# A change to a kernel

A Trainium2 kernel in Tile for eight cores. Each change is traced through the code before it is run; then its result is given, and at the end why.

## The inputs

From the reference program:

~~~python
D_MODEL = 1024
BATCH = 1
SEQ = 512
DEPTH = 1
HEAD_DIM = 64
MOBA_HEADS = D_MODEL // (2 * HEAD_DIM)
DIFF_HEADS = D_MODEL // (4 * HEAD_DIM)
MOBA_WIDTH = MOBA_HEADS * HEAD_DIM
DIFF_QK_WIDTH = DIFF_HEADS * 2 * HEAD_DIM
DIFF_V_DIM = 2 * HEAD_DIM
DIFF_WIDTH = DIFF_HEADS * DIFF_V_DIM
MIX_WIDTH = MOBA_WIDTH + DIFF_WIDTH
IN_PROJ_WIDTH = 3 * MOBA_WIDTH + 2 * DIFF_QK_WIDTH + DIFF_WIDTH
MOBA_BLOCK = 256
MOBA_TOPK = 3
MOBA_QCHUNK = 32
DENSE_QBLOCK = 128
FFN_HIDDEN = ((8 * D_MODEL + 3 * 256 - 1) // (3 * 256)) * 256
ROPE_THETA = 10000.0
RMS_EPS = 1e-6
kernel_name = "hymba_moba_diffattn_swiglu"
_drawn_inputs = setup_float32
def setup_float32(seed: int = 0) -> dict:
    key = jax.random.key(0)
    ks = jax.random.split(key, 17)
    f32 = jnp.float32
    def nrm(k, shape, scale):
        return jax.random.normal(k, shape, f32) * scale
    def gain(k, shape):
        return 1.0 + 0.02 * jax.random.normal(k, shape, f32)
    L = DEPTH
    return {
        "x": jax.random.normal(ks[0], (BATCH, SEQ, D_MODEL), f32),
        "attn_norm": gain(ks[1], (L, D_MODEL)),
        "w_in": nrm(ks[2], (L, D_MODEL, IN_PROJ_WIDTH), D_MODEL ** -0.5),
        "moba_q_norm": gain(ks[3], (L, HEAD_DIM)),
        "moba_k_norm": gain(ks[4], (L, HEAD_DIM)),
        "diff_q_norm": gain(ks[5], (L, HEAD_DIM)),
        "diff_k_norm": gain(ks[6], (L, HEAD_DIM)),
        "lambda_q1": nrm(ks[7], (L, HEAD_DIM), 0.1),
        "lambda_k1": nrm(ks[8], (L, HEAD_DIM), 0.1),
        "lambda_q2": nrm(ks[9], (L, HEAD_DIM), 0.1),
        "lambda_k2": nrm(ks[10], (L, HEAD_DIM), 0.1),
        "diff_subln": gain(ks[11], (L, DIFF_V_DIM)),
        "w_out": nrm(ks[12], (L, MIX_WIDTH, D_MODEL), MIX_WIDTH ** -0.5),
        "ffn_norm": gain(ks[13], (L, D_MODEL)),
        "w_gate": nrm(ks[14], (L, D_MODEL, FFN_HIDDEN), D_MODEL ** -0.5),
        "w_up": nrm(ks[15], (L, D_MODEL, FFN_HIDDEN), D_MODEL ** -0.5),
        "w_down": nrm(ks[16], (L, FFN_HIDDEN, D_MODEL), FFN_HIDDEN ** -0.5),
    }
def setup_float32(seed=0):
    import zlib
    import numpy as np
    out = dict(_drawn_inputs(seed))
    spreads = {}
    factors = {'attn_norm': 2.757,
     'moba_q_norm': 8.0,
     'moba_k_norm': 8.0,
     'diff_q_norm': 4.857,
     'diff_k_norm': 4.754,
     'lambda_k1': 2.926,
     'lambda_q2': 7.528,
     'lambda_k2': 8.0,
     'diff_subln': 4.741,
     'ffn_norm': 4.152}
    for name, (base, spread) in spreads.items():
        noise = np.random.default_rng([zlib.crc32(name.encode()), seed]).standard_normal(out[name].shape)
        drawn = base * np.exp(spread * noise) if base else spread * noise
        out[name] = __import__('jax').numpy.asarray(drawn.astype(out[name].dtype))
    for name, factor in factors.items():
        out[name] = (out[name] * factor).astype(out[name].dtype)
    return out
def setup_inputs():
    return {k: jnp.asarray(v).astype(jnp.bfloat16) for k, v in setup_float32(0).items()}
~~~

## The kernel

This version passes the check below.

~~~python
import math
import ml_dtypes
import numpy as np
import concourse.bass as bass
from concourse import mybir
from concourse.kernels.custom_comms.operand import get_peer_info
from concourse.libnrt import ArmIdentity
BF = mybir.dt.bfloat16
F16 = mybir.dt.float16
F32 = mybir.dt.float32
ACT = mybir.ActivationFunctionType
ALU = mybir.AluOpType
AX = mybir.AxisListType
P = 128
EPS = 1e-6
GROUPS = [list(range(8))]
HALF = 1408
CHUNKS = [(0, 512), (512, 512), (1024, 384)]
ORDER = """
xp30:pe xp10:pe ssq0:act vaT:pe xp20:pe ga:dve xp00:pe xp21:pe xp11:pe xp31:pe xe02:dve ssqs:act xe01:act xp01:pe
xsT:pe xe00:act vqT:pe mse0:dve xe03:dve vsT:pe ssq1:act gs:dve projq0:pe gb:dve epsd0:pool projk0:pe cpq0:act xsE:dve
mse1:dve rot0q0:dve a2ax:pool epsd1:pool gotx:net sqq0:act sqk0:act pe1q0:pe pe1k0:pe lnq0:act rot1q0:dve cpk0:act
lnk0:act exq0:act ssqr:dve rot0k0:dve pe2q0:pe projk1:pe rot1k0:dve mse2:dve sqk1:act rs1:pool exk0:act mse3:dve
cpk1:act lam0:pool epsd2:pool epsd3:pool projq1:pe rs3:pool lam1:dve out1q0:dve cpq1:act pe2k0:pe pe1k1:pe sqq1:act
out0q0:dve rot1k1:dve rot0q1:dve outk0:dve v0:pe pe1q1:pe rot1q1:dve lam2:act S00:pe rot0k1:dve S10:pe rs0:pool
lnk1:act S11:pe M10:dve pe2k1:pe S01:pe exk1:act M11:dve outk1:dve lnq1:act pe2q1:pe ve0:act v1:pe exq1:act rs2:pool
M00:dve out1q1:dve E11:act out0q1:dve E00:act E10:act S12:pe lam3:pool S13:pe T11:pe M01:dve M12:dve S03:pe M13:dve
ve1:act M03:dve R11:dve E01:act E12:act v2:pe ve2:dve E13:act C11:dve T12:pe E03:act v3:pe T13:pe ve3:act T10:pe
R12:dve V11:pe C12:dve V12:pe C10:act R10:dve R03:dve C13:dve O11:dve S02:pe R13:dve V10:pe O12:act lam4:pool V13:pe
T00:pe D11:pool vbT:pe O10:act D12:pool M02:dve T01:pe T03:pe D10:dve R01:dve O13:act D13:dve E02:act T02:pe a2a1:pool
C01:dve C03:dve gf:dve C00:act V03:pe V00:pe R00:dve V01:pe C02:dve R02:dve O01:dve O03:dve zx0:pe D01:dve V02:pe
O00:act got1:net D03:pool D00:dve O02:act D02:dve cb1:dve a2a0:pool cb0:dve dsq2:dve dsq3:act got0:net zx1:pe dsq0:dve
dsq1:act warm:pe dmn:dve drs:act dn1:act dn3:dve dn0:dve mT:pe warm2:pe dn2:act dT:pe mE:dve opm1:pe opm0:pe dE:dve
opd0:pe silu:act hE0:dve opd1:pe g0a:pe sq20:act x2E0:dve sq21:act ss2:pe hE2:dve g0b:pe ssl:dve x2E1:dve swap:pool
"""
def input_shard_spec():
    return {
        "w_out": (None, None, "hbm"),
        "w_gate": (None, None, "hbm"),
        "w_up": (None, None, "hbm"),
        "w_down": (None, "hbm", None),
    }
def _tables():
    pos = np.arange(512, dtype=np.float64)
    inv = 1.0 / (10000.0 ** (np.arange(0, 64, 2) / 64.0))
    ang = inv[:, None] * pos[None, :]
    cos = np.tile(np.cos(ang), (4, 1))
    sin = np.tile(np.sin(ang), (4, 1))
    t16 = np.concatenate([cos[:, :256], sin[:, :256], cos[:, 256:], sin[:, 256:]], axis=1).astype(np.float16)
    perm = np.zeros((P, P))
    for b in range(2):
        for i in range(32):
            perm[b * 64 + 32 + i, b * 64 + i] = -1.0
            perm[b * 64 + i, b * 64 + 32 + i] = 1.0
    ones = np.ones((P, P))
    blk = np.zeros((P, P))
    blk[:64, :64] = 1.0 / 64
    blk[64:, 64:] = 1.0 / 64
    i = np.arange(P)
    mq = np.where(i[None, :] > i[:, None], -1e30, 0.0)
    tb = np.concatenate([ones, blk, perm, mq], axis=1).astype(ml_dtypes.bfloat16)
    sel = np.zeros((2, 2, P, P))
    for h in range(2):
        sel[h, h] = np.eye(P)
    sel = sel.transpose(2, 0, 1, 3).reshape(P, 4 * P).astype(ml_dtypes.bfloat16)
    return t16, tb, np.eye(P).astype(ml_dtypes.bfloat16), sel
class _Plan:
    def __init__(self):
        self.ops = {}
        self.then = {}
        self.insts = {}
    def add(self, name, eng, deps, fn, alloc=None, uses=()):
        self.ops[name] = dict(eng=eng if isinstance(eng, dict) else {eng[0]: eng[1]}, deps=list(deps), fn=fn,
                              alloc=alloc, uses=([alloc] if alloc else []) + list(uses))
    def arrive(self, name, t):
        self.ops[name] = dict(at=t, deps=[])
    def run(self, order):
        for item in order.split():
            name, eng = item.split(":")
            self.insts[name] = self.ops[name]["fn"](eng)
            for issue in self.then.get(name, ()):
                issue()
def _after(tc, inst, *deps):
    for d in deps:
        tc.add_manual_dep(
            inst.ins, d.ins.name,
            mybir.DependencyInfo(mybir.DependencyClass.Sync, mybir.DependencyReason.DATA), reason="order of loads")
def kernel(tc, ins, outs):
    nc = tc.nc
    with tc.manual_schedule():
        _body(tc, nc, ins, outs)
def _body(tc, nc, ins, outs):
    x = ins["x"][0]
    out = outs[0][0]
    t16_np, tb_np, id_np, sel_np = _tables()
    t16_d = nc.inline_tensor(t16_np, name="t16")
    tb_d = nc.inline_tensor(tb_np, name="tb")
    id_d = nc.inline_tensor(id_np, name="idt")
    sel_d = nc.inline_tensor(sel_np, name="sel")
    with (
        tc.sbuf_pool(name="wts", bufs=1) as wp,
        tc.sbuf_pool(name="acts", bufs=1) as ap_,
        tc.sbuf_pool(name="work", bufs=3) as wk,
        tc.psum_pool(name="ps", bufs=8) as pp,
    ):
        def bank(name, dt=F32):
            return pp.tile([P, 2048 // (4 if dt == F32 else 2)], dt, name=name, tag="bank")
        idt = wp.tile([P, P], BF, name="idt")
        ident = idt[:]
        xt = [ap_.tile([P, 1024], BF, name=f"x{t}") for t in range(2)]
        xs = ap_.tile([P, 256], BF, name="xs")
        nc.scalar.dma_start(out=idt[:], in_=id_d[:, :])
        nc.scalar.dma_start(out=xt[1][:], in_=x[P:2 * P, :])
        nc.scalar.preload_act_table_set("natural_log_exp_and_others")
        nc.sync.dma_start(out=xt[0][:], in_=x[0:P, :])
        va = wp.tile([8, P], BF, name="va")
        nc.gpsimd.dma_start(out=va[:], in_=ins["attn_norm"][0].rearrange("(k p) -> k p", p=P))
        dummy = wp.tile([P, 512], BF, name="dummy")
        nc.vector.memset(dummy[:], 0.0)
        pid = nc.sync.partition_id()
        off64 = nc.sync.snap(pid * 64)
        srow = nc.sync.snap((pid // 4) * 128 + 256)
        scol = nc.sync.snap((pid % 4) * 256)
        vs = wp.tile([2, P], BF, name="vs")
        apid = nc.scalar.partition_id()
        acol = nc.scalar.snap((apid % 4) * 256)
        nc.scalar.dma_start(out=vs[:], in_=ins["attn_norm"][0][bass.ds(acol, 256)].rearrange("(k p) -> k p", p=P))
        nc.sync.dma_start(out=xs[:], in_=x[bass.ds(srow, P), bass.ds(scol, 256)])
        w3 = ins["w_in"][0].rearrange("(k p) e -> p k e", p=P)
        wraw = wp.tile([P, 8, 448], BF, name="wraw")
        def load_w(dst, seg):
            return nc.sync.dma_start(out=wraw[:, :, dst:dst + 64], in_=w3[:, :, seg * 512:(seg + 1) * 512][:, :, bass.ds(off64, 64)])
        t16 = wp.tile([P, 2, 2, 256], F16, name="t16")
        tb = wp.tile([P, 4, P], BF, name="tb")
        for dst, seg in ((0, 0), (64, 3), (128, 1), (192, 4)):
            load_w(dst, seg)
        vq = wp.tile([2, P], BF, name="vq")
        nc.gpsimd.dma_start(out=vq[0:1, 0:64], in_=ins["moba_q_norm"][0:1, :])
        nc.gpsimd.dma_start(out=vq[0:1, 64:128], in_=ins["diff_q_norm"][0:1, :])
        nc.gpsimd.dma_start(out=vq[1:2, 0:64], in_=ins["moba_k_norm"][0:1, :])
        nc.gpsimd.dma_start(out=vq[1:2, 64:128], in_=ins["diff_k_norm"][0:1, :])
        nc.sync.dma_start(out=t16[:, 0], in_=t16_d[:, 0:512].rearrange("p (a b) -> p a b", a=2))
        nc.sync.dma_start(out=tb[:].rearrange("p a b -> p (a b)"), in_=tb_d[:, :])
        ones, blk, perm, mq = (tb[:, i, :] for i in range(4))
        vb = wp.tile([5, P], BF, name="vb")
        lv = wp.tile([P, 4, 64], BF, name="lv")
        nc.sync.dma_start(out=vb[4:5, :], in_=ins["diff_subln"][0:1, :])
        for i, nm in enumerate(("lambda_q1", "lambda_k1", "lambda_q2", "lambda_k2")):
            nc.sync.dma_start(out=lv[:, i, :], in_=ins[nm][0:1, :].broadcast_to([P, 64]))
        xr = ap_.tile([P, 512], BF, name="xr")
        sel = wp.tile([P, 2, P], BF, name="sel")
        wo = wp.tile([P, 8, 512], BF, name="wo")
        wo_d = ins["w_out"][0].rearrange("(k p) e -> p k e", p=P)
        wg = wp.tile([P, 8, HALF], BF, name="wg")
        wu = wp.tile([P, 8, HALF], BF, name="wu")
        wd = wp.tile([P, 11, 1024], BF, name="wd")
        wd_d = ins["w_down"][0].rearrange("(k p) e -> p k e", p=P)
        off128 = nc.sync.snap((pid // 2) * 128)
        mine = nc.sync.snap((pid % 2) * 512)
        other = nc.sync.snap(512 - (pid % 2) * 512)
        selo = nc.sync.snap((pid % 2) * 256)
        def late_loads(first):
            ld = load_w(256, 2)
            _after(tc, ld, *first)
            nc.sync.dma_start(out=wraw[:, :, 320:448], in_=w3[:, :, 2560:3072][:, :, bass.ds(off128, 128)])
            nc.sync.dma_start(out=t16[:, 1], in_=t16_d[:, 512:1024].rearrange("p (a b) -> p a b", a=2))
            nc.sync.dma_start(out=vb[0:4, :], in_=ins["ffn_norm"][0][bass.ds(mine, 512)].rearrange("(k p) -> k p", p=P))
            nc.sync.dma_start(out=xr[:], in_=x[bass.ds(off128, P), bass.ds(mine, 512)])
            nc.sync.dma_start(out=sel[:].rearrange("p a b -> p (a b)"), in_=sel_d[:, bass.ds(selo, 256)])
            for k in (4, 0):
                nc.sync.dma_start(out=wo[:, k:k + 4, :], in_=wo_d[:, k:k + 4, :])
            gu_load(0, 0, 0)
            gu_load(0, 0, 1)
            gu_load(1, 0, 0)
        def gu_load(c, half, i):
            lo, n = CHUNKS[c]
            src = ins[("w_gate", "w_up")[i]][0][bass.ds(other if half else mine, 512), lo:lo + n]
            return nc.sync.dma_start(out=(wg, wu)[i][:, 4 * half:4 * half + 4, lo:lo + n], in_=src.rearrange("(k p) e -> p k e", p=P))
        def wd_load(k0, k1, lo, n):
            return nc.sync.dma_start(out=wd[:, k0:k1, lo:lo + n], in_=wd_d[:, k0:k1, lo:lo + n])
        vt = ap_.tile([P, 4, 192], BF, name="vt")
        qz = [ap_.tile([P, 512], F16, name=f"qz{m}") for m in range(2)]
        nc.vector.memset(qz[0][64:128, :], 0.0)
        nc.vector.memset(qz[1][0:64, :], 0.0)
        mh = wp.tile([P, 4], F32, name="mh")
        nc.vector.memset(mh[:], -0.5)
        pw = bank("pw")
        for i in range(5):
            nc.tensor.matmul(pw[:], lhsT=dummy[:, 0:P], rhs=dummy[:], start=True, stop=True)
        PIECES = [(0, 256), (256, 256), (512, 256), (768, 128), (896, 128)]
        DIRECT = 3
        ya = [wo[:, :, 0:256], wo[:, :, 256:512], wraw[:, :, 0:256]]
        ya += [ap_.tile([P, 8, n], BF, name=f"ya{i}")[:] for i, (lo, n) in enumerate(PIECES) if i >= DIRECT]
        STORES = [(0, 2), (2, 3), (3, 5)]
        rx = ap_.tile([P, 8, 256], F16, name="rx")
        rq8 = ap_.tile([P, 8, 1], F32, name="rq8")
        rom = ap_.tile([P, 8, 64], BF, name="rom")
        rod = ap_.tile([P, 8, 128], BF, name="rod")
        hTr = ap_.tile([P, 4, P], BF, name="hTr")
        ssr = ap_.tile([P, 1], F32, name="ssr")
        arms = [ArmIdentity(k, n=128) for k in range(128)]
        place = {a.logical: a.pa for a in arms}
        opened = tc.collective(replica_groups=GROUPS, shared_outs=[rx[:], rq8[:], rom[:], rod[:], hTr[:], ssr[:]], sems=5)
        cc = opened.__enter__()
        plan = _Plan()
        add = plan.add
        B = {}
        for nm, t in (("x0", 2.85), ("x1", 3.8), ("xs", 4.0), ("vs", 4.9), ("wq", 5.4), ("wk", 6.9), ("t16a", 7.3), ("tb", 7.7), ("fifo", 6.7),
                      ("wv", 10.9), ("t16b", 11.4), ("va", 3.1), ("vq", 4.8), ("vb", 11.4), ("lv", 8.2), ("xr", 12.5)):
            plan.arrive(nm, t)
        def E(e):
            return nc.vector if e == "dve" else nc.gpsimd
        def scaled(e, dst, src, s):
            if e == "act":
                return nc.scalar.activation(dst, src, ACT.Copy, scale=s)
            return nc.vector.tensor_scalar(out=dst, in0=src, scalar1=s, scalar2=None, op0=ALU.mult)
        def take(name, dt=F32):
            B[name] = bank(name.split(".")[0], dt)
            return B[name]
        ga = wp.tile([P, 8], F32, name="ga")
        add("vaT", ("pe", 0.05), ["va"], lambda e: nc.tensor.transpose(take("pv", BF)[:, 0:8], va[:], ident[0:8, 0:8]), alloc="pv")
        add("ga", ("dve", 0.07), ["vaT"], lambda e: nc.vector.tensor_scalar(
            out=ga[:], in0=B["pv"][:, 0:8], scalar1=1.0 / 16, scalar2=None, op0=ALU.mult), uses=["pv"])
        gb = wp.tile([P, 2], F32, name="gb")
        def f_gb(e):
            nc.vector.tensor_scalar(out=gb[:, 0:1], in0=B["pgb"][:, 0:1], scalar1=0.125, scalar2=None, op0=ALU.mult)
            nc.vector.tensor_copy(gb[:, 1:2], B["pgb"][:, 1:2])
        add("vqT", ("pe", 0.05), ["vq"], lambda e: nc.tensor.transpose(take("pgb", BF)[:, 0:2], vq[:], ident[0:2, 0:2]), alloc="pgb")
        add("gb", ("dve", 0.14), ["vqT"], f_gb, uses=["pgb"])
        gf = wp.tile([P, 5], F32, name="gf")
        def f_gf(e):
            nc.vector.tensor_copy(gf[:, 0:4], B["pgf"][:, 0:4])
            nc.vector.tensor_scalar(out=gf[:, 4:5], in0=B["pgf"][:, 4:5], scalar1=0.8, scalar2=None, op0=ALU.mult)
        add("vbT", ("pe", 0.05), ["vb"], lambda e: nc.tensor.transpose(take("pgf", BF)[:, 0:5], vb[:], ident[0:5, 0:5]), alloc="pgf")
        add("gf", ("dve", 0.14), ["vbT"], f_gf, uses=["pgf"])
        gsub = gf[:, 4:5]
        xT = ap_.tile([P, 8, 256], F16, name="xT")
        xsend = ap_.tile([P, 256], F16, name="xsend")
        qsend = ap_.tile([P, 1], F32, name="qsend")
        ss = ap_.tile([P, 4], F32, name="ss")
        mse = ap_.tile([P, 4], F32, name="mse")
        rs = ap_.tile([P, 4], F32, name="rs")
        epsd = ap_.tile([P, 4, P], BF, name="epsd")
        def f_ssq(t):
            def f(e):
                sq = wk.tile([P, 1024], BF, name="sqx")
                if e == "act":
                    nc.scalar.activation(sq[:], xt[t][:], ACT.Square, accum_out=ss[:, t:t + 1])
                else:
                    nc.vector.scalar_tensor_tensor(out=sq[:], in0=xt[t][:], scalar=1.0, in1=xt[t][:], op0=ALU.mult, op1=ALU.mult, accum_out=ss[:, t:t + 1])
            return f
        def f_xp(h, j, t):
            def f(e):
                if t == 0:
                    take(f"pt.{h}{j}", BF)
                for i in range(2):
                    k = 2 * j + i
                    nc.tensor.transpose(
                        B[f"pt.{h}{j}"][:, i * 512 + t * P:i * 512 + (t + 1) * P], xt[2 * h + t][:, k * P:(k + 1) * P], ident)
            return f
        def f_xe(h, j):
            def f(e):
                for i in range(2):
                    k = 2 * j + i
                    scaled(e, xT[:, k, :], B[f"pt.{h}{j}"][:, i * 512:i * 512 + 256], ga[:, k:k + 1])
            return f
        def f_mse(t):
            return lambda e: nc.vector.tensor_scalar(
                out=mse[:, t:t + 1], in0=ss[:, t:t + 1], scalar1=1.0 / (1024 * 256), scalar2=EPS / 256, op0=ALU.mult, op1=ALU.add)
        def f_epsd(t):
            return lambda e: E(e).tensor_scalar(out=epsd[:, t, :], in0=ident, scalar1=mse[:, t:t + 1], scalar2=EPS, op0=ALU.mult, op1=ALU.mult)
        def f_rs(t):
            return lambda e: nc.gpsimd.tensor_tensor(out=rs[:, t:t + 1], in0=mse[:, t:t + 1], in1=mh[:, 0:1], op=ALU.pow)
        for t in range(2):
            add(f"ssq{t}", {"act": 1.04, "dve": 1.14}, [f"x{t}"], f_ssq(t))
        for t in range(4):
            add(f"mse{t}", ("dve", 0.07), [f"ssq{t}" if t < 2 else "ssqr"], f_mse(t))
            add(f"epsd{t}", ("pool", 0.34), [f"mse{t}"], f_epsd(t))
            add(f"rs{t}", ("pool", 0.5), [f"mse{t}"], f_rs(t))
        for j in range(4):
            b = f"pt.0{j}"
            add(f"xp{j}0", ("pe", 0.2), ["x0"], f_xp(0, j, 0), alloc=b)
            add(f"xp{j}1", ("pe", 0.2), ["x1", f"xp{j}0"], f_xp(0, j, 1), uses=[b])
            add(f"xe0{j}", {"dve": 0.52, "act": 0.72}, [f"xp{j}1", "ga"], f_xe(0, j), uses=[b])
        gs = wp.tile([P, 2], F32, name="gs")
        send = []
        def f_xsT(e):
            pt = take("ptx", BF)
            for i in range(2):
                nc.tensor.transpose(pt[:, i * P:(i + 1) * P], xs[:, i * P:(i + 1) * P], ident)
        def f_xsE(e):
            for i in range(2):
                send.append(scaled(e, xsend[:, i * P:(i + 1) * P], B["ptx"][:, i * P:(i + 1) * P], gs[:, i:i + 1]))
        def f_ssqs(e):
            sq = wk.tile([P, 256], BF, name="sqs", bufs=1)
            acc = qsend[:]
            if e == "act":
                i = nc.scalar.activation(sq[:], xs[:], ACT.Square, accum_out=acc)
            else:
                i = nc.vector.scalar_tensor_tensor(out=sq[:], in0=xs[:], scalar=1.0, in1=xs[:], op0=ALU.mult, op1=ALU.mult, accum_out=acc)
            send.append(i)
        def f_a2ax(e):
            inc = cc.remote_dma_broadcast_einops(rx[:], xsend[:], remote_sem=cc.sems[0], repeat="R p f -> S p R f")
            inc += cc.remote_dma_broadcast_einops(rq8[:], qsend[:], remote_sem=cc.sems[0], repeat="R p f -> S p R f")
            cc.wait_inc(cc.sems[0], inc, acquire=[rx[:], rq8[:]])
            late_loads(send)
        add("vsT", ("pe", 0.05), ["vs"], lambda e: nc.tensor.transpose(take("pvs", BF)[:, 0:2], vs[:], ident[0:2, 0:2]), alloc="pvs")
        add("gs", ("dve", 0.07), ["vsT"], lambda e: nc.vector.tensor_scalar(
            out=gs[:], in0=B["pvs"][:, 0:2], scalar1=1.0 / 16, scalar2=None, op0=ALU.mult), uses=["pvs"])
        add("xsT", ("pe", 0.2), ["xs"], f_xsT, alloc="ptx")
        add("xsE", {"dve": 0.4, "act": 0.5}, ["xsT", "gs"], f_xsE, uses=["ptx"])
        add("ssqs", {"dve": 0.34, "act": 0.4}, ["xs"], f_ssqs)
        add("a2ax", ("pool", 0.5), ["xsE", "ssqs"], f_a2ax)
        add("gotx", ("net", 2.35), ["a2ax", "fifo"], lambda e: None)
        add("ssqr", ("dve", 0.08), ["gotx"], lambda e: nc.vector.tensor_reduce(
            out=ss[:, 2:4], in_=rq8[:].rearrange("p (t j) o -> p t (j o)", t=2), axis=AX.X, op=ALU.add))
        XDEP = [[f"xe0{j}" for j in range(4)], ["gotx"]]
        def x_moving(h, k):
            if h == 0:
                return xT[:, k, :]
            return rx[:, k // 2:8:4, (k % 2) * P:(k % 2 + 1) * P]
        def x_rows(t, k):
            if t < 2:
                return xT[:, k, t * P:(t + 1) * P]
            return rx[:, 4 * (t - 2) + k // 2, (k % 2) * P:(k % 2 + 1) * P]
        kT = ap_.tile([P, 512], F16, name="kT")
        T = {}
        def f_proj(n, h):
            lo = {"q": 0, "k": 128}[n]
            def f(e):
                pq = take(f"pq.{n}{h}")
                for k in range(8):
                    nc.tensor.matmul(pq[:, 0:256] if h == 0 else pq[:, 0:256].rearrange("p (a b) -> p a b", a=2), lhsT=wraw[:, k, lo:lo + P], rhs=x_moving(h, k), start=(k == 0), stop=(k == 7))
            return f
        def f_cp(n, h):
            def f(e):
                T["g", n, h] = wk.tile([P, 256], F16, name="qg", bufs=4)
                g = gb[:, 0:1] if n == "q" else gb[:, 1:2]
                nc.scalar.activation(T["g", n, h][:], B[f"pq.{n}{h}"][:, 0:256], ACT.Copy, scale=g)
            return f
        def f_sq(n, h):
            def f(e):
                T["s", n, h] = wk.tile([P, 256], BF, name="sqq", bufs=4)
                nc.scalar.activation(T["s", n, h][:], B[f"pq.{n}{h}"][:, 0:256], ACT.Square)
            return f
        def f_rot(n, h, i):
            def f(e):
                T[i, n, h] = wk.tile([P, 256], F16, name=f"rot{i}", bufs=4)
                E(e).tensor_tensor(out=T[i, n, h][:], in0=T["g", n, h][:], in1=t16[:, h, i, :], op=ALU.mult)
            return f
        def f_pe1(n, h):
            def f(e):
                pm = take(f"pm.{n}{h}")
                nc.tensor.matmul(pm[:, 0:256], lhsT=ones, rhs=epsd[:, 2 * h:2 * h + 2, :].rearrange("p a b -> p (a b)"), start=True, stop=False)
                nc.tensor.matmul(pm[:, 0:256], lhsT=blk, rhs=T["s", n, h][:], start=False, stop=True)
            return f
        def f_pe2(n, h):
            def f(e):
                pr = take(f"pr.{n}{h}")
                nc.tensor.matmul(pr[:, 0:256], lhsT=ident, rhs=T[0, n, h][:], start=True, stop=False)
                nc.tensor.matmul(pr[:, 0:256], lhsT=perm, rhs=T[1, n, h][:], start=False, stop=True)
            return f
        def f_ln(n, h):
            def f(e):
                T["r", n, h] = wk.tile([P, 256], F32, name="rq", bufs=4)
                nc.scalar.activation(T["r", n, h][:], B[f"pm.{n}{h}"][:, 0:256], ACT.Ln)
            return f
        def f_ex(n, h):
            return lambda e: nc.scalar.activation(T["r", n, h][:], T["r", n, h][:], ACT.Exp, scale=-0.5)
        def f_out(n, h, p0, m, d):
            return lambda e: nc.vector.tensor_tensor(
                out=d[p0:p0 + m, h * 256:(h + 1) * 256], in0=B[f"pr.{n}{h}"][p0:p0 + m, 0:256], in1=T["r", n, h][p0:p0 + m, :], op=ALU.mult)
        for h in range(2):
            for n in "qk":
                b, c, d = f"pq.{n}{h}", f"pm.{n}{h}", f"pr.{n}{h}"
                add(f"proj{n}{h}", ("pe", 0.95 if h == 0 else 1.06), ["w" + n] + XDEP[h], f_proj(n, h), alloc=b)
                add(f"cp{n}{h}", ("act", 0.36), [f"proj{n}{h}", "gb"], f_cp(n, h), uses=[b])
                add(f"sq{n}{h}", ("act", 0.26), [f"proj{n}{h}"], f_sq(n, h), uses=[b])
                for i in range(2):
                    add(f"rot{i}{n}{h}", {"dve": 0.2, "pool": 0.63}, [f"cp{n}{h}", "t16a" if h == 0 else "t16b"], f_rot(n, h, i))
                add(f"pe1{n}{h}", ("pe", 0.27), [f"sq{n}{h}", f"epsd{2 * h}", f"epsd{2 * h + 1}", "tb"], f_pe1(n, h), alloc=c)
                add(f"pe2{n}{h}", ("pe", 0.27), [f"rot0{n}{h}", f"rot1{n}{h}", "tb"], f_pe2(n, h), alloc=d)
                add(f"ln{n}{h}", ("act", 0.26), [f"pe1{n}{h}"], f_ln(n, h), uses=[c])
                add(f"ex{n}{h}", ("act", 0.31), [f"ln{n}{h}"], f_ex(n, h))
                if n == "q":
                    add(f"out1q{h}", ("dve", 0.33), [f"ex{n}{h}", f"pe2{n}{h}"], f_out(n, h, 64, 64, qz[1]), uses=[d])
                    add(f"out0q{h}", ("dve", 0.33), [f"ex{n}{h}", f"pe2{n}{h}"], f_out(n, h, 0, 64, qz[0]), uses=[d])
                else:
                    add(f"outk{h}", ("dve", 0.33), [f"ex{n}{h}", f"pe2{n}{h}"], f_out(n, h, 0, P, kT), uses=[d])
        def f_v(t):
            def f(e):
                pv_ = take(f"pvv.{t}")
                for k in range(8):
                    nc.tensor.matmul(pv_[:, 0:192], lhsT=x_rows(t, k), rhs=wraw[:, k, 256:448], start=(k == 0), stop=(k == 7))
            return f
        def f_ve(t):
            def f(e):
                scaled(e, vt[:, t, :], B[f"pvv.{t}"][:, 0:192], rs[:, t:t + 1])
            return f
        for t in range(4):
            add(f"v{t}", ("pe", 0.8), ["wv"] + XDEP[t // 2], f_v(t), alloc=f"pvv.{t}")
            add(f"ve{t}", {"act": 0.3, "dve": 0.33}, [f"v{t}", f"rs{t}"], f_ve(t), uses=[f"pvv.{t}"])
        so = [ap_.tile([P, 8, 64], BF, name="som"), ap_.tile([P, 8, 128], BF, name="sod")]
        ro = [rom, rod]
        VT, DV = [vt[:, :, 0:64], vt[:, :, 64:192]], [64, 128]
        def f_S(m, t):
            def f(e):
                w = (t + 1) * P
                s = take(f"s.{m}{t}")
                nc.tensor.matmul(s[:, 0:w], lhsT=qz[m][:, t * P:w], rhs=kT[:, 0:w], start=True, stop=False)
                nc.tensor.matmul(s[:, t * P:w], lhsT=ident, rhs=mq, start=False, stop=True)
            return f
        def f_M(m, t):
            def f(e):
                w = (t + 1) * P
                T["nm", m, t] = wk.tile([P, 1], F32, name="nm", bufs=8)
                nc.vector.tensor_reduce(out=T["nm", m, t][:], in_=B[f"s.{m}{t}"][:, 0:w], axis=AX.X, op=ALU.max, negate=True)
            return f
        def f_E(m, t):
            def f(e):
                w = (t + 1) * P
                T["sm", m, t] = wk.tile([P, 1], F32, name="sm", bufs=8)
                T["p", m, t] = wk.tile([P, 512], BF, name="pb", bufs=8)
                return nc.scalar.activation(T["p", m, t][:, 0:w], B[f"s.{m}{t}"][:, 0:w], ACT.Exp, bias=T["nm", m, t][:], accum_out=T["sm", m, t][:])
            return f
        def f_T(m, t):
            def f(e):
                pt = take(f"ptp.{m}{t}", BF)
                for k in range(t + 1):
                    nc.tensor.transpose(pt[:, k * P:(k + 1) * P], T["p", m, t][:, k * P:(k + 1) * P], ident)
            return f
        def f_C(m, t):
            def f(e):
                w = (t + 1) * P
                T["pT", m, t] = wk.tile([P, 512], BF, name="pT", bufs=8)
                src = B[f"ptp.{m}{t}"][:, 0:w]
                if e == "act":
                    nc.scalar.copy(T["pT", m, t][:, 0:w], src)
                else:
                    nc.vector.tensor_copy(T["pT", m, t][:, 0:w], src)
            return f
        def f_R(m, t):
            def f(e):
                T["rc", m, t] = wk.tile([P, 1], F32, name="rc", bufs=8)
                nc.vector.reciprocal(T["rc", m, t][:], T["sm", m, t][:])
            return f
        def f_V(m, t):
            def f(e):
                po = take(f"po.{m}{t}")
                for k in range(t + 1):
                    nc.tensor.matmul(po[:, 0:DV[m]], lhsT=T["pT", m, t][:, k * P:(k + 1) * P], rhs=VT[m][:, k, :], start=(k == 0), stop=(k == t))
            return f
        def f_O(m, t):
            def f(e):
                return scaled(e, so[m][:, 2 * t, :], B[f"po.{m}{t}"][:, 0:DV[m]], T["rc", m, t][:])
            return f
        def f_D(m, t):
            def f(e):
                dst, src = so[m][:, 2 * t + 1, :], so[m][:, 2 * t, :]
                return nc.scalar.copy(dst, src) if e == "act" else E(e).tensor_copy(dst, src)
            return f
        for m in (1, 0):
            for t in range(4):
                w = (t + 1) * P
                n = f"{m}{t}"
                hs = range(t // 2 + 1)
                add("S" + n, ("pe", 0.066 + w / 1950), [f"out{m}q{t // 2}"] + [f"outk{h}" for h in hs], f_S(m, t), alloc="s." + n)
                add("M" + n, ("dve", 0.07 + w / 960), ["S" + n], f_M(m, t), uses=["s." + n])
                add("E" + n, ("act", 0.24 + w / 1200), ["M" + n], f_E(m, t), uses=["s." + n])
                add("T" + n, ("pe", 0.066 * (t + 1)), ["E" + n], f_T(m, t), alloc="ptp." + n)
                add("C" + n, {"dve": 0.07 + w / 1920, "act": 0.15 + w / 1200}, ["T" + n], f_C(m, t), uses=["ptp." + n])
                add("V" + n, ("pe", 0.066 * (t + 1)), ["C" + n] + [f"ve{k}" for k in range(t + 1)], f_V(m, t), alloc="po." + n)
                add("R" + n, ("dve", 0.08), ["E" + n], f_R(m, t))
                add("O" + n, {"act": 0.25 if m else 0.2, "dve": 0.26 if m else 0.2}, ["V" + n, "R" + n], f_O(m, t), uses=["po." + n])
                add("D" + n, {"pool": 0.3, "dve": 0.12, "act": 0.2}, ["O" + n], f_D(m, t))
        def paced(at, gates, *loads):
            def issue():
                for i, load in enumerate(loads):
                    ld = load()
                    if not i:
                        _after(tc, ld, *[plan.insts[g] for g in gates])
            plan.then.setdefault(at, []).append(issue)
        def gul(*a):
            return lambda: gu_load(*a)
        paced("a2a1", [f"{w}1{t}" for t in range(4) for w in "OD"], gul(1, 0, 1))
        paced("a2a0", [f"{w}0{t}" for t in range(4) for w in "OD"], gul(0, 1, 0), gul(0, 1, 1), gul(1, 1, 0), gul(1, 1, 1))
        paced("swap", ["ssl"], gul(2, 0, 0), gul(2, 0, 1), gul(2, 1, 0), gul(2, 1, 1),
              lambda: wd_load(0, 6, 0, 512), lambda: wd_load(6, 11, 0, 512), lambda: wd_load(0, 11, 512, 256),
              lambda: wd_load(0, 11, 768, 256))
        def a2a(m):
            inc = cc.remote_dma_broadcast_einops(ro[m][:], so[m][:], remote_sem=cc.sems[1 + m], rearrange="R p S f -> S p R f")
            cc.wait_inc(cc.sems[1 + m], inc, acquire=[ro[m][:]])
        for m in (1, 0):
            add(f"a2a{m}", ("pool", 0.5), [f"{w}{m}{t}" for t in range(4) for w in "OD"] + (["gotx"] if m else ["got1"]), lambda e, m=m: a2a(m))
            add(f"got{m}", ("net", 1.7 if m else 1.35), [f"a2a{m}"], lambda e: None)
        lp = ap_.tile([P, 2, 64], F32, name="lp")
        ls = ap_.tile([P, 2], F32, name="ls")
        le = ap_.tile([P, 2], F32, name="le")
        nlam = ap_.tile([P, 1], F32, name="nlam")
        lam0 = 0.8 - 0.6 * math.exp(0.0)
        add("lam0", ("pool", 0.4), ["lv"], lambda e: nc.gpsimd.tensor_tensor(out=lp[:], in0=lv[:, 0:4:2, :], in1=lv[:, 1:4:2, :], op=ALU.mult))
        add("lam1", ("dve", 0.2), ["lam0"], lambda e: nc.vector.tensor_reduce(out=ls[:], in_=lp[:], axis=AX.X, op=ALU.add))
        add("lam2", ("act", 0.1), ["lam1"], lambda e: nc.scalar.activation(le[:], ls[:], ACT.Exp))
        add("lam3", ("pool", 0.2), ["lam2"], lambda e: nc.gpsimd.tensor_tensor(out=nlam[:], in0=le[:, 1:2], in1=le[:, 0:1], op=ALU.subtract))
        add("lam4", ("pool", 0.2), ["lam3"], lambda e: nc.gpsimd.tensor_scalar(out=nlam[:], in0=nlam[:], scalar1=-lam0, scalar2=None, op0=ALU.add))
        mT = ap_.tile([P, 8, P], BF, name="mT")
        cb = ap_.tile([P, 4, P], F32, name="cb")
        dss = ap_.tile([P, 4], F32, name="dss")
        drs = ap_.tile([P, 4], F32, name="drs")
        dn = ap_.tile([P, 4, P], BF, name="dn")
        def f_cb(i):
            return lambda e: nc.vector.scalar_tensor_tensor(
                out=cb[:, 2 * i:2 * i + 2, :], in0=rod[:, 4 * i + 1:4 * i + 4:2, :], scalar=nlam[:], in1=rod[:, 4 * i:4 * i + 4:2, :],
                op0=ALU.mult, op1=ALU.add)
        for i in range(2):
            add(f"cb{i}", ("dve", 0.4), ["got1", "lam4"], f_cb(i))
        def f_dsq(j):
            def f(e):
                jk = wk.tile([P, P], F32, name="jk", bufs=4)
                if e == "act":
                    nc.scalar.activation(jk[:], cb[:, j, :], ACT.Square, accum_out=dss[:, j:j + 1])
                else:
                    nc.vector.scalar_tensor_tensor(out=jk[:], in0=cb[:, j, :], scalar=1.0, in1=cb[:, j, :], op0=ALU.mult, op1=ALU.mult, accum_out=dss[:, j:j + 1])
            return f
        def f_drs(e):
            nc.scalar.activation(drs[:], drs[:], ACT.Ln)
            nc.scalar.activation(drs[:], drs[:], ACT.Exp, scale=-0.5)
        def f_dT(e):
            pt = take("ptd", BF)
            for j in range(4):
                nc.tensor.transpose(pt[:, j * P:(j + 1) * P], dn[:, j, :], ident)
        def f_mT(e):
            pt = take("ptm", BF)
            for i in range(4):
                nc.tensor.transpose(pt[:, i * P:(i + 1) * P], rom[:, 2 * i:2 * i + 2, :].rearrange("p a b -> p (a b)"), ident)
        def f_mE(e):
            src = B["ptm"][:, 0:512].rearrange("p (a b) -> p a b", a=4)
            if e == "act":
                nc.scalar.copy(mT[:, 0:4, :], src)
            else:
                nc.vector.tensor_copy(mT[:, 0:4, :], src)
        for j in range(4):
            add(f"dsq{j}", {"dve": 0.2, "act": 0.3}, [f"cb{j // 2}"], f_dsq(j))
            add(f"dn{j}", {"dve": 0.2, "act": 0.26}, ["drs"], lambda e, j=j: scaled(e, dn[:, j, :], cb[:, j, :], drs[:, j:j + 1]))
        add("dmn", ("dve", 0.07), [f"dsq{j}" for j in range(4)], lambda e: nc.vector.tensor_scalar(
            out=drs[:], in0=dss[:], scalar1=1.0 / 128, scalar2=EPS, op0=ALU.mult, op1=ALU.add))
        add("drs", ("act", 0.34), ["dmn"], f_drs)
        add("silu", ("act", 1.28), ["drs"], lambda e: nc.scalar.preload_act_table_set("silu_and_others"))
        add("warm2", ("pe", 0.53), ["mT"], lambda e: [f_warm(e) for i in range(2)], uses=["pw2"])
        add("dT", ("pe", 0.26), ["warm2"] + [f"dn{j}" for j in range(4)], f_dT, alloc="ptd")
        add("dE", {"dve": 0.4, "act": 0.58}, ["dT", "gf"], lambda e: scaled(
            e, mT[:, 4:8, :], B["ptd"][:, 0:512].rearrange("p (a b) -> p a b", a=4), gsub), uses=["ptd"])
        add("mT", ("pe", 0.26), ["got0", "warm"], f_mT, alloc="ptm")
        add("mE", {"dve": 0.33, "act": 0.58}, ["mT"], f_mE, uses=["ptm"])
        def f_warm(e):
            nc.tensor.matmul(B["pw2"][:], lhsT=dummy[:, 0:P], rhs=dummy[:], start=True, stop=True)
        def f_warm0(e):
            take("pw2")
            for i in range(3):
                f_warm(e)
        add("warm", ("pe", 0.8), ["a2a0"], f_warm0, alloc="pw2")
        started = {}
        def f_zx(n):
            def f(e):
                po = take(f"po{n}")
                nc.tensor.matmul(po[:, 0:256], lhsT=dummy[:, 0:P], rhs=dummy[:, 0:256], start=True, stop=False)
                for i in range(2):
                    fb = 2 * n + i
                    nc.tensor.matmul(po[:, i * P:(i + 1) * P], lhsT=xr[:, fb * P:(fb + 1) * P], rhs=ident, start=False, stop=False)
            return f
        def f_op(n, lo):
            def f(e):
                started[n] = started.get(n, 0) + 1
                for i in range(2):
                    fb = 2 * n + i
                    for k in range(lo, lo + 4):
                        nc.tensor.matmul(B[f"po{n}"][:, i * P:(i + 1) * P], lhsT=wo[:, k, fb * P:(fb + 1) * P], rhs=mT[:, k, :],
                                         start=False, stop=started[n] == 2 and i == 1 and k == lo + 3)
            return f
        for n in range(2):
            add(f"zx{n}", ("pe", 0.27), ["xr"], f_zx(n), alloc=f"po{n}")
            add(f"opm{n}", ("pe", 0.53), ["mE", f"zx{n}"], f_op(n, 0), uses=[f"po{n}"])
            add(f"opd{n}", ("pe", 0.53), ["dE", f"zx{n}"], f_op(n, 4), uses=[f"po{n}"])
        hT = ap_.tile([P, 4, P], BF, name="hT")
        x2T = ap_.tile([P, 4, P], BF, name="x2T")
        sq2 = ap_.tile([P, 4, P], BF, name="sq2")
        ssl = ap_.tile([P, 1], F32, name="ssl")
        r2 = ap_.tile([P, 1], F32, name="r2")
        def f_hE(k0):
            def f(e):
                src = B[f"po{k0 // 2}"][:, 0:256]
                if e == "dve":
                    return nc.vector.tensor_tensor(
                        out=hT[:, k0:k0 + 2, :], in0=src.rearrange("p (a b) -> p a b", a=2),
                        in1=gf[:, k0:k0 + 2].unsqueeze(2).broadcast_to([P, 2, P]), op=ALU.mult)
                for i in range(2):
                    inst = nc.scalar.activation(hT[:, k0 + i, :], src[:, i * P:(i + 1) * P], ACT.Copy, scale=gf[:, k0 + i:k0 + i + 1])
                return inst
            return f
        def f_x2E(n):
            def f(e):
                src = B[f"po{n}"][:, 0:256].rearrange("p (a b) -> p a b", a=2)
                if e == "act":
                    nc.scalar.copy(x2T[:, 2 * n:2 * n + 2, :], src)
                else:
                    nc.vector.tensor_copy(x2T[:, 2 * n:2 * n + 2, :], src)
            return f
        def f_sq2(n):
            return lambda e: nc.scalar.activation(
                sq2[:, 2 * n:2 * n + 2, :], B[f"po{n}"][:, 0:256].rearrange("p (a b) -> p a b", a=2), ACT.Square)
        def f_ss2(e):
            pss = take("pss")
            for k in range(4):
                nc.tensor.matmul(pss[:, 0:1], lhsT=sq2[:, k, :], rhs=ones[:, 0:1], start=(k == 0), stop=(k == 3))
        def f_swap(e):
            for arm in tc.SwitchCoreId(engines=[mybir.EngineType.Pool], n=128):
                to = get_peer_info(arm.pa, place[arm.logical ^ 1])
                back = get_peer_info(place[arm.logical ^ 1], arm.pa)
                for sem, dst, src in ((cc.sems[3], hTr, hT), (cc.sems[4], ssr, ssl)):
                    cc.remote_dma(dst[:], src[:], remote_sem=sem, pid=to.peer_pid, routing_id=to.peer_routing_id, dma_engine_mask=to.peer_dma_mask)
                    cc.wait_inc(sem, back.peer_dma_mask.bit_count(), acquire=[dst[:]])
        def f_g0(lo):
            def f(e):
                for i in range(2):
                    if lo == 0:
                        take(f"gu{i}")
                    for k in range(lo, lo + 2):
                        nc.tensor.matmul(B[f"gu{i}"][:], lhsT=hT[:, k, :], rhs=(wg, wu)[i][:, k, 0:512], start=(k == 0), stop=False)
            return f
        for n in range(2):
            k0 = 2 * n
            add(f"hE{k0}", {"dve": 0.34, "act": 0.5}, [f"opm{n}", f"opd{n}", "gf"], f_hE(k0), uses=[f"po{n}"])
            add(f"sq2{n}", ("act", 0.3), [f"opm{n}", f"opd{n}"], f_sq2(n), uses=[f"po{n}"])
            add(f"x2E{n}", {"dve": 0.34, "act": 0.3}, [f"opm{n}", f"opd{n}"], f_x2E(n), uses=[f"po{n}"])
        add("ss2", ("pe", 0.1), ["sq20", "sq21"], f_ss2, alloc="pss")
        add("ssl", ("dve", 0.07), ["ss2"], lambda e: nc.vector.tensor_copy(ssl[:], B["pss"][:, 0:1]), uses=["pss"])
        add("swap", ("pool", 0.5), ["ssl", "hE0", "hE2"], f_swap)
        add("g0a", ("pe", 1.05), ["hE0"], f_g0(0), alloc="gu0", uses=["gu1"])
        add("g0b", ("pe", 1.05), ["hE2", "g0a"], f_g0(2), uses=["gu0", "gu1"])
        plan.run(ORDER)
        opened.__exit__(None, None, None)
        opened = tc.collective(replica_groups=GROUPS, shared_outs=[wo[:], wraw[:]] + ya[DIRECT:], sems=len(PIECES) + DIRECT)
        cc = opened.__enter__()
        nc.vector.tensor_tensor(out=r2[:], in0=ssl[:], in1=ssr[:], op=ALU.add)
        nc.vector.tensor_scalar(out=r2[:], in0=r2[:], scalar1=1.0 / 1024, scalar2=EPS, op0=ALU.mult, op1=ALU.add)
        nc.gpsimd.tensor_tensor(out=r2[:], in0=r2[:], in1=mh[:, 0:1], op=ALU.pow)
        aT = ap_.tile([P, 11, P], BF, name="aT")
        gu = {(0, 0): B["gu0"], (0, 1): B["gu1"]}
        def gate_up(c, half):
            lo, n = CHUNKS[c]
            for i in range(2):
                if (c, i) not in gu:
                    gu[c, i] = bank("pgu")
                for k in range(4):
                    nc.tensor.matmul(gu[c, i][:, 0:n], lhsT=(hT, hTr)[half][:, k, :], rhs=(wg, wu)[i][:, 4 * half + k, lo:lo + n],
                                     start=half == 0 and k == 0, stop=half == 1 and k == 3)
        aas = {}
        def act(c):
            lo, n = CHUNKS[c]
            sg = wk.tile([P, 512], BF, name="sg")
            nc.scalar.activation(sg[:, 0:n], gu[c, 0][:, 0:n], ACT.Silu, scale=r2[:])
            aas[c] = wk.tile([P, 512], BF, name="aa")
            nc.vector.scalar_tensor_tensor(out=aas[c][:, 0:n], in0=gu[c, 1][:, 0:n], scalar=r2[:], in1=sg[:, 0:n], op0=ALU.mult, op1=ALU.mult)
        def actT(c):
            lo, n = CHUNKS[c]
            pt = bank("pta", BF)
            for i in range(n // P):
                nc.tensor.transpose(pt[:, i * P:(i + 1) * P], aas[c][:, i * P:(i + 1) * P], ident)
            nc.vector.tensor_copy(aT[:, lo // P:(lo + n) // P, :], pt[:, 0:n].rearrange("p (a b) -> p a b", b=P))
        gate_up(1, 0)
        gate_up(0, 1)
        act(0)
        gate_up(1, 1)
        actT(0)
        act(1)
        gate_up(2, 0)
        actT(1)
        gate_up(2, 1)
        act(2)
        y = ap_.tile([P, 1024], BF, name="y")
        pd = {}
        def down(i, fs):
            lo, n = PIECES[i]
            if i not in pd:
                pd[i] = bank("pd")
            for f in fs:
                nc.tensor.matmul(pd[i][:, 0:n], lhsT=aT[:, f, :], rhs=wd[:, f, lo:lo + n], start=(f == 0), stop=False)
        def y_piece(i):
            lo, n = PIECES[i]
            for k in range(lo // P, (lo + n) // P):
                nc.tensor.matmul(pd[i][:, k * P - lo:(k + 1) * P - lo], lhsT=x2T[:, k % 4, :], rhs=sel[:, k // 4, :], start=False, stop=(k + 1) * P == lo + n)
            if i % 2 == 0 and i < DIRECT:
                nc.vector.tensor_copy(y[:, lo:lo + n], pd[i][:, 0:n])
            else:
                nc.scalar.copy(y[:, lo:lo + n], pd[i][:, 0:n])
        down(0, range(0, 7))
        actT(2)
        down(0, range(7, 11))
        y_piece(0)
        for i in range(1, len(PIECES)):
            down(i, range(11))
            y_piece(i)
        done = cc.sems[len(PIECES):]
        for arm in tc.SwitchCoreId(engines=[mybir.EngineType.Pool], n=128):
            rank = arm.logical % 8
            root = place[arm.logical - rank]
            if rank:
                to = get_peer_info(arm.pa, root)
                for i, (lo, n) in enumerate(PIECES[:DIRECT]):
                    cc.remote_dma(ya[i][:, rank, :], y[:, lo:lo + n], remote_sem=cc.sems[i], local_sem=done[i],
                                  pid=to.peer_pid, routing_id=to.peer_routing_id, dma_engine_mask=to.peer_dma_mask)
            else:
                total = sum(get_peer_info(place[arm.logical + r], root).peer_dma_mask.bit_count() for r in range(1, 8))
                cc.wait_entry_barrier(synchronizes=[wo[:], wraw[:]])
                for i in range(DIRECT):
                    cc.wait_inc(cc.sems[i], total, acquire=[ya[i]])
        for i in range(DIRECT, len(PIECES)):
            lo, n = PIECES[i]
            inc = cc.remote_dma_broadcast_einops(ya[i], y[:, lo:lo + n], remote_sem=cc.sems[i], repeat="R p f -> S p R f")
            cc.wait_inc(cc.sems[i], inc, acquire=[ya[i]])
        for arm in tc.SwitchCoreId(engines=[mybir.EngineType.Pool], n=128):
            rank = arm.logical % 8
            if rank:
                to = get_peer_info(arm.pa, place[arm.logical - rank])
                for i, (lo, n) in enumerate(PIECES[:DIRECT]):
                    cc.wait_inc(done[i], to.peer_dma_mask.bit_count(), acquire_for_writing=[y[:, lo:lo + n]], block_collective=True)
        opened.__exit__(None, None, None)
        for i0, i1 in STORES:
            lo0, hi0 = PIECES[i0][0], sum(PIECES[i1 - 1])
            yo = ap_.tile([P, 4, hi0 - lo0], BF, name=f"yo{i0}")
            for i in range(i0, i1):
                lo, n = PIECES[i]
                a = 1 if i < DIRECT else 0
                sl = slice(lo - lo0, lo - lo0 + n)
                nc.vector.tensor_tensor(out=yo[:, a:4, sl], in0=ya[i][:, 2 * a:8:2, :], in1=ya[i][:, 2 * a + 1:8:2, :], op=ALU.add)
                if a:
                    nc.vector.tensor_tensor(out=yo[:, 0, sl], in0=y[:, lo:lo + n], in1=ya[i][:, 1, :], op=ALU.add)
            nc.sync.dma_start(out=out[:, lo0:hi0].rearrange("(a p) f -> p a f", p=P), in_=yo[:])
~~~

## The check

Each version is built for the chip and then run in the instruction-level simulator with its race detector on. The run must end, and the outputs must be finite and agree with the reference within bounds. A version can fail by a data race, a semaphore race, a deadlock, NaN or inf, wrong values, a read of memory that it has not written, or a refusal by the build. The simulator fills memory that was never written with NaN and refuses most reads of bytes that still belong to an earlier tile. Tile gives a tile its slot at its first write; tiles of one tag take their slots in the order in which the code first writes them, while other ready work may be reordered; a deadlock over slots is found when the kernel is built.

## Change 1, to the kernel above

~~~diff
--- before.py
+++ after.py
@@ -188,10 +188,11 @@
         for i in range(5):
             nc.tensor.matmul(pw[:], lhsT=dummy[:, 0:P], rhs=dummy[:], start=True, stop=True)
         PIECES = [(0, 256), (256, 256), (512, 256), (768, 128), (896, 128)]
-        DIRECT = 3
+        DIRECT = 5
         ya = [wo[:, :, 0:256], wo[:, :, 256:512], wraw[:, :, 0:256]]
-        ya += [ap_.tile([P, 8, n], BF, name=f"ya{i}")[:] for i, (lo, n) in enumerate(PIECES) if i >= DIRECT]
-        STORES = [(0, 2), (2, 3), (3, 5)]
+        ya += [wraw[:, :, 256:384], ap_.tile([P, 8, 128], BF, name="ya4")[:]]
+        nc.vector.memset(ya[4], 0.0)
+        STORES = [(0, 1), (1, 2), (2, 3), (3, 5)]
         rx = ap_.tile([P, 8, 256], F16, name="rx")
         rq8 = ap_.tile([P, 8, 1], F32, name="rq8")
         rom = ap_.tile([P, 8, 64], BF, name="rom")
@@ -639,7 +640,7 @@
         add("g0b", ("pe", 1.05), ["hE2", "g0a"], f_g0(2), uses=["gu0", "gu1"])
         plan.run(ORDER)
         opened.__exit__(None, None, None)
-        opened = tc.collective(replica_groups=GROUPS, shared_outs=[wo[:], wraw[:]] + ya[DIRECT:], sems=len(PIECES) + DIRECT)
+        opened = tc.collective(replica_groups=GROUPS, shared_outs=[wo[:], wraw[:]] + ya[4:], sems=len(PIECES) + DIRECT)
         cc = opened.__enter__()
         nc.vector.tensor_tensor(out=r2[:], in0=ssl[:], in1=ssr[:], op=ALU.add)
         nc.vector.tensor_scalar(out=r2[:], in0=r2[:], scalar1=1.0 / 1024, scalar2=EPS, op0=ALU.mult, op1=ALU.add)
@@ -689,7 +690,7 @@
             lo, n = PIECES[i]
             for k in range(lo // P, (lo + n) // P):
                 nc.tensor.matmul(pd[i][:, k * P - lo:(k + 1) * P - lo], lhsT=x2T[:, k % 4, :], rhs=sel[:, k // 4, :], start=False, stop=(k + 1) * P == lo + n)
-            if i % 2 == 0 and i < DIRECT:
+            if i == 0:
                 nc.vector.tensor_copy(y[:, lo:lo + n], pd[i][:, 0:n])
             else:
                 nc.scalar.copy(y[:, lo:lo + n], pd[i][:, 0:n])
@@ -711,7 +712,7 @@
                                   pid=to.peer_pid, routing_id=to.peer_routing_id, dma_engine_mask=to.peer_dma_mask)
             else:
                 total = sum(get_peer_info(place[arm.logical + r], root).peer_dma_mask.bit_count() for r in range(1, 8))
-                cc.wait_entry_barrier(synchronizes=[wo[:], wraw[:]])
+                cc.wait_entry_barrier(synchronizes=[wo[:], wraw[:]] + ya[4:])
                 for i in range(DIRECT):
                     cc.wait_inc(cc.sems[i], total, acquire=[ya[i]])
         for i in range(DIRECT, len(PIECES)):
@@ -734,5 +735,5 @@
                 sl = slice(lo - lo0, lo - lo0 + n)
                 nc.vector.tensor_tensor(out=yo[:, a:4, sl], in0=ya[i][:, 2 * a:8:2, :], in1=ya[i][:, 2 * a + 1:8:2, :], op=ALU.add)
                 if a:
-                    nc.vector.tensor_tensor(out=yo[:, 0, sl], in0=y[:, lo:lo + n], in1=ya[i][:, 1, :], op=ALU.add)
+                    (nc.vector if i < 3 else nc.gpsimd).tensor_tensor(out=yo[:, 0, sl], in0=y[:, lo:lo + n], in1=ya[i][:, 1, :], op=ALU.add)
             nc.sync.dma_start(out=out[:, lo0:hi0].rearrange("(a p) f -> p a f", p=P), in_=yo[:])
~~~

### Trace

1. Hunks in order.
 - `DIRECT = 5`. `ya[3]` becomes `wraw[:, :, 256:384]`, and `ya[4]` a `[P, 8, 128]` BF tile with a VectorE memset. `STORES` has four groups.
 - The second collective's `shared_outs` ends in `ya[4:]`; `sems=len(PIECES) + DIRECT` goes from 8 to 10.
 - In `y_piece`, piece 2 moves from VectorE to ScalarE.
 - The root's `wait_entry_barrier` also lists `ya[4:]`.
 - The row-0 add runs on `nc.gpsimd` for pieces 3 and 4.
 - Through `DIRECT`, unprinted in the diff: the two SwitchCoreId loops now cover five pieces, the broadcast loop covers none, and `a` is 1 for every piece.

2. Shapes of the landing areas. `wraw` is `[P, 8, 448]`, so 256:384 is in range and 128 wide, the `n` of PIECES[3]. `ya[2]` holds columns 0:256 of each row; the two do not share a byte. `ya[4]` is 128 wide, matching (896, 128). `cc.remote_dma(ya[i][:, rank, :], y[:, lo:lo + n], ...)` gives `[P, 128]` to `[P, 128]` for i = 3 and 4. List length: three plus two, equal to len(PIECES).

3. Is `wraw[:, :, 256:384]` still needed when a remote core writes it? Its readers are `f_v`, with `rhs=wraw[:, k, 256:448]`, for t = 0..3. They feed `vt`, then V, O, the exchanges and finally `y`, so on the root itself they are long past by the time of its down projection. But the remote writer is another core, so the root's own progress must be published. `shared_outs=[wo[:], wraw[:]] + ya[4:]` names the whole of `wraw`, and the root arm has `cc.wait_entry_barrier(synchronizes=[wo[:], wraw[:]] + ya[4:])`. The new area lies inside a buffer already named, so it falls under the same list. Loads into these columns (`load_w(256, 2)` and the 320:448 load) precede `f_v` by data.

4. Can the memset of `ya[4]` erase data that has arrived, or race with it? `nc.vector.memset(ya[4], 0.0)` stands beside the early set-up, before `plan.run(ORDER)`. A remote write for piece 4 needs the second collective open on the root. `ya[4:]` at index 4 is a one-element list holding exactly this view, present in both `shared_outs` and `synchronizes`. Had the old slice `ya[DIRECT:]` remained it would be empty; both places use the literal 4. The memset is covered.

5. Do senders wait for the entry barrier, now that no broadcast follows? The body of `remote_dma` is not printed. What is printed is that the non-root arm issues `cc.remote_dma` before any other collective call in this collective, both before and after the change, and the old broadcasts came later in program order. A later broadcast could not have ordered an earlier send, so the removal takes away no ordering for pieces 0 to 2, and pieces 3 and 4 use the identical call. The root never sends, and it names the barrier explicitly.

6. Semaphore counts. `cc.sems` has 10: 0..4 remote, `done = cc.sems[5:]` with 5 entries.
 - For i = 0, root: `total` is the sum of `peer_dma_mask.bit_count()` over r = 1..7; each of seven senders posts its own mask count to `cc.sems[0]`.
 - i = 2 and i = 4 are the same on sems 2 and 4.
 - A sender's `local_sem=done[4]` is `cc.sems[9]`, in range, and its second arm waits `to.peer_dma_mask.bit_count()` on it.
 
 Each semaphore serves one piece, and full totals are awaited. That meets the DMA-semaphore warning of the Trainium skill's DMA page, that only a full count means all data landed. The removed broadcasts took their `wait_inc` with them in the same loop, so no wait is orphaned.

7. Does a wait cycle appear? A non-root Pool queue issues sends 0..4, each needing its `y` piece, which comes from local TensorE and ScalarE/VectorE work. The root Pool queue waits for the barrier and then sems 0..4. Nothing in any core's production of `y` waits on the root's Pool queue after that: the last Pool input to it is `r2` through `pow`, issued earlier. The GpSimd adds come after `opened.__exit__`, behind all those waits. No return edge is found.

8. Piece 2 on ScalarE: `nc.scalar.copy(y[:, 512:768], pd[2][:, 0:256])` reads PSUM and writes SBUF, which ScalarE may do. PSUM allocation is untouched: `pd` banks are taken in the same order, each with one reader. Copy needs no particular anchor; the Trainium skill's ScalarE page puts copy in every table set.

9. Final sums on the root, by hand.
 - Group (0, 1): lo0 = 0, hi0 = 256, `sl` = 0:256, `yo0` is `[P, 4, 256]`. Rows 1..3 take `ya[0][:, 2:8:2] + ya[0][:, 3:8:2]`, ranks 2+3, 4+5, 6+7. Row 0 takes `y + ya[0][:, 1]`, ranks 0+1.
 - Group (1, 2): 256:512.
 - Group (3, 5): lo0 = 768, hi0 = 1024; i = 3 fills 0:128, i = 4 fills 128:256.
 
 Row 0 of `ya` is never written by a peer, and never read: `a` = 1 starts at index 2, and the other add takes index 1. All eight ranks count once.

10. Is the GpSimd add legal? `yo`, `y` and `ya[i]` are all SBUF BF; GpSimd is barred from PSUM, and none of them is there. Its output row 0 is disjoint from rows 1:4 written by VectorE. `y[:, 768:1024]` was written by ScalarE, a cross-engine edge that Tile tracks, and the store of `yo[:]` reads both engines' rows, so it waits for both. Partitions are the same on every operand, so no Q7 core reads another core's lanes.

11. What do non-root cores read? They execute the same sums. `ya[0..2]` hold weights there, as before; `ya[3]` holds V-projection weights, loaded; `ya[4]` holds zeros from the memset. Without it this would be unwritten memory; `nc.vector.memset(ya[4], 0.0)` closes that. Values are finite. Do those outputs matter? They now differ in columns 768:1024 as well. In the passing version columns 0:768 on non-root cores were already sums with `wo` and `wraw` weights, so a comparison of those cores' outputs would have failed before. The compared output has to be the root's.

12. Space: the old `ya3` tile of 2048 bytes goes. The `yo` tiles come to four of 2048 against 4096 + 2048 + 2048, an equal total. Names `yo0`, `yo1`, `yo2`, `yo3` are distinct.

13. Weighing. The riskiest new access is the remote write into `ya[4]` after a local memset, closed on the root by `shared_outs=[wo[:], wraw[:]] + ya[4:]`. What remains is unprinted collective behaviour on non-root cores when no broadcast follows. Nothing printed points to a failure; the forecast is a pass.

Verdict before the run: it passes the check (chance of passing: 84 in 100).

### Result

The version passed the check.

## Why change 1 passed

A near version read memory that it had not written, or went out of bounds:

~~~text
concourse.bass_interp.WorkerFailure: Worker process crashed during simulation: 2 (exit code 1), 3 (exit code 1), 5 (exit code 1), 8 (exit code 1)
Worker 2 raised RuntimeError: Attempt to read data for sbuf tensor ya3_167 (id: 29) accessed memory that's uninitialized
(The other workers' errors are in this exception's `raised`, and on stderr.)
~~~

From that version to this one:

~~~diff
--- before.py
+++ after.py
@@ -191,5 +191,6 @@
         DIRECT = 5
         ya = [wo[:, :, 0:256], wo[:, :, 256:512], wraw[:, :, 0:256]]
-        ya += [ap_.tile([P, 8, n], BF, name=f"ya{i}")[:] for i, (lo, n) in enumerate(PIECES) if i >= 3]
+        ya += [wraw[:, :, 256:384], ap_.tile([P, 8, 128], BF, name="ya4")[:]]
+        nc.vector.memset(ya[4], 0.0)
         STORES = [(0, 1), (1, 2), (2, 3), (3, 5)]
         rx = ap_.tile([P, 8, 256], F16, name="rx")
@@ -640,5 +641,5 @@
         plan.run(ORDER)
         opened.__exit__(None, None, None)
-        opened = tc.collective(replica_groups=GROUPS, shared_outs=[wo[:], wraw[:]] + ya[3:], sems=len(PIECES) + DIRECT)
+        opened = tc.collective(replica_groups=GROUPS, shared_outs=[wo[:], wraw[:]] + ya[4:], sems=len(PIECES) + DIRECT)
         cc = opened.__enter__()
         nc.vector.tensor_tensor(out=r2[:], in0=ssl[:], in1=ssr[:], op=ALU.add)
@@ -712,5 +713,5 @@
             else:
                 total = sum(get_peer_info(place[arm.logical + r], root).peer_dma_mask.bit_count() for r in range(1, 8))
-                cc.wait_entry_barrier(synchronizes=[wo[:], wraw[:]] + ya[3:])
+                cc.wait_entry_barrier(synchronizes=[wo[:], wraw[:]] + ya[4:])
                 for i in range(DIRECT):
                     cc.wait_inc(cc.sems[i], total, acquire=[ya[i]])
~~~

The likeliest place to break is the final sum on the seven non-root cores. With `DIRECT = 5` every send goes to `root`, so no peer fills those cores' `ya`. Yet every core runs `in0=ya[i][:, 2 * a:8:2, :]`, `in1=ya[i][:, 2 * a + 1:8:2, :]` and, as `a` is now 1 for all pieces, `in1=ya[i][:, 1, :]`.

The near version kept pieces 3 and 4 in fresh `ap_` tiles that nothing wrote there, and worker 2 stopped on `ya3_167` as "uninitialized". The rule comes from the check and the message: an add like these may not read unwritten bytes. The message names the tile but not the reader; in the printed code the adds are the only instructions that read it.

The line that builds the last two entries of `ya` became two lines; the other two hunks only change `ya[3:]` to `ya[4:]`, since `wraw[:]` already covers piece 3. `wraw[:, :, 256:384]` gives piece 3 bytes already filled by `load_w(256, 2)` and the load into `wraw[:, :, 320:448]`. `nc.vector.memset(ya[4], 0.0)` fills the other tile. Earlier, the broadcasts wrote `ya3` and `ya4` on every core, and pieces 0 to 2 stood in loaded `wo` and `wraw`.

Ordering on the root stays covered: `wraw[:]` and `ya[4:]` stand in `shared_outs`, so the senders' data is declared against the last `f_v` reads and the memset. The adds wait for the totals through `acquire=[ya[i]]`.

The trace in hindsight. Step 11 decided it: non-root cores run the same adds, and loaded weights or the memset make those bytes written.

Step 7 is false in "The root Pool queue waits for the barrier and then sems 0..4", and in placing the GpSimd adds "behind all those waits". Those `cc.wait_inc` calls have no `block_collective=True`, so they execute nothing on Pool; later accesses to `ya[i]` wait. The absence of a cycle still holds.

Step 13 ranks the remote write into `ya[4]` as riskiest; the near run shows that the unwritten read was the nearer risk.

Steps 5 and 13 left sender ordering and unprinted collective behaviour open. The pass settles both for the simulator's detector; a chip run is not run.

To carry over. When a broadcast into a buffer becomes a send to one root, check who writes that buffer on every other core that still runs the code reading it, and that each new landing area is in the collective's `shared_outs` and barrier list.
